# Earlier per-head preparation units, a split restore of the residual, and regrouped R and Y accumulation in the chunk loop

A Trainium2 kernel in raw Bass, reviewed for correctness before it was run.

## The reference

~~~python
import math
import jax, jax.numpy as jnp
from jax import lax
import numpy as np
D_MODEL = 1024
BATCH = 1
SEQ = 1024
DEPTH = 1
DEC_BATCH = 8
DEC_SEQ = 1
PAST_LEN = 2048
PAGE_SIZE = 128
RW_HEADS = 8
RW_HEAD = 64
RW_WIDTH = RW_HEADS * RW_HEAD
DECAY_LORA = 64
AAA_LORA = 64
GATE_LORA = 128
RW_COLS = 3 * RW_WIDTH + DECAY_LORA + AAA_LORA + GATE_LORA
RW_GN_EPS = 1e-5 * RW_HEAD * RW_HEAD
DA_HEADS = 4
DA_QK = 64
DA_V = 2 * DA_QK
DA_QK_WIDTH = 2 * DA_HEADS * DA_QK
DA_V_WIDTH = DA_HEADS * DA_V
DA_COLS = 2 * DA_QK_WIDTH + DA_V_WIDTH
GATE_COLS = 2 * D_MODEL
IN_COLS = RW_COLS + DA_COLS + GATE_COLS
D_FF = 128 * ((8 * D_MODEL // 3 + 127) // 128)
ROPE_THETA = 10000.0
Q_BLOCK = 128
NORM_EPS = 1e-6
F32 = jnp.float32
kernel_name = "rwkv7_diffattn_macaron_hybrid_step"
def rms_norm(x, g):
    xf = x.astype(F32)
    y = xf * lax.rsqrt(jnp.mean(jnp.square(xf), axis=-1, keepdims=True) + NORM_EPS)
    return (y * g.astype(F32)).astype(x.dtype)
def swiglu(x, w_up, w_down):
    gate, up = jnp.split(x @ w_up, 2, axis=-1)
    return (jax.nn.silu(gate) * up) @ w_down
def rope(x, pos):
    half = x.shape[-1] // 2
    inv = ROPE_THETA ** (-jnp.arange(half, dtype=F32) / half)
    ang = pos.astype(F32)[:, None] * inv[None, :]
    cos = jnp.cos(ang)[:, None, :]
    sin = jnp.sin(ang)[:, None, :]
    xf = x.astype(F32)
    x1, x2 = xf[..., :half], xf[..., half:]
    return jnp.concatenate([x1 * cos - x2 * sin, x2 * cos + x1 * sin], axis=-1).astype(x.dtype)
def diff_attn_core(q, k, v, q_pos, k_pos, lam):
    b, tq = q.shape[:2]
    tk = k.shape[1]
    s = jnp.einsum("bqhd,bkhd->bhqk", q, k).astype(F32) * (DA_QK ** -0.5)
    s = jnp.where(k_pos[None, :] <= q_pos[:, None], s, -jnp.inf)
    p = jax.nn.softmax(s, axis=-1).reshape(b, DA_HEADS, 2, tq, tk)
    w = p[:, :, 0] - lam * p[:, :, 1]
    return jnp.einsum("bhqk,bkhd->bqhd", w.astype(v.dtype), v)
def diff_attn_prompt(q, k, v, lam):
    b, s = q.shape[:2]
    nb = s // Q_BLOCK
    pos = jnp.arange(s, dtype=jnp.int32)
    qb = q.reshape(b, nb, Q_BLOCK, 2 * DA_HEADS, DA_QK).swapaxes(0, 1)
    pb = pos.reshape(nb, Q_BLOCK)
    out = lax.map(lambda a: diff_attn_core(a[0], k, v, a[1], pos, lam), (qb, pb))
    return out.swapaxes(0, 1).reshape(b, s, DA_HEADS, DA_V)
def diff_attn_sample(q, k_new, v_new, cache_k, cache_v, page_table, lam):
    t = q.shape[1]
    n_past = page_table.shape[1] * PAGE_SIZE
    q_pos = n_past + jnp.arange(t, dtype=jnp.int32)
    k_pos = jnp.arange(n_past + t, dtype=jnp.int32)
    def one(args):
        qi, ki, vi, pt = args
        kp = cache_k[pt].reshape(n_past, 2 * DA_HEADS, DA_QK)
        vp = cache_v[pt].reshape(n_past, DA_HEADS, DA_V)
        kk = jnp.concatenate([kp, ki.astype(kp.dtype)], axis=0)
        vv = jnp.concatenate([vp, vi.astype(vp.dtype)], axis=0)
        return diff_attn_core(qi[None], kk[None], vv[None], q_pos, k_pos, lam)[0].astype(qi.dtype)
    return lax.map(one, (q, k_new, v_new, page_table))
def wkv7_scan(state0, r, w, k, v, a, b):
    def step(S, inp):
        r_t, w_t, k_t, v_t, a_t, b_t = inp
        Sa = jnp.einsum("bhij,bhj->bhi", S, a_t)
        S = S * w_t[:, :, None, :] + Sa[..., None] * b_t[:, :, None, :] + v_t[..., None] * k_t[:, :, None, :]
        return S, jnp.einsum("bhij,bhj->bhi", S, r_t)
    xs = tuple(t.swapaxes(0, 1) for t in (r, w, k, v, a, b))
    S, ys = lax.scan(step, state0, xs)
    return ys.swapaxes(0, 1), S
def rwkv7_branch(z, z_last, wkv0, lp):
    bsz, t, _ = z.shape
    z_prev = jnp.concatenate([z_last[:, None, :].astype(z.dtype), z[:, :-1]], axis=1)
    zm = z + (z_prev - z) * lp["rw_mu"]
    o1 = RW_WIDTH
    o4 = 3 * RW_WIDTH + DECAY_LORA
    r, k, v, wd, ad, gd = jnp.split(zm, [o1, 2 * o1, 3 * o1, o4, o4 + AAA_LORA], axis=-1)
    w_log = -jax.nn.softplus(-(lp["rw_w0"] + jnp.tanh(wd) @ lp["rw_w2"]).astype(F32)) - 0.5
    decay = jnp.exp(-jnp.exp(w_log))
    a = jax.nn.sigmoid(lp["rw_a0"] + ad @ lp["rw_a2"])
    g = jax.nn.sigmoid(gd) @ lp["rw_g2"]
    heads = lambda u: u.reshape(bsz, t, RW_HEADS, RW_HEAD).astype(F32)
    kk = heads(k * lp["rw_k_k"])
    kk = kk / jnp.maximum(jnp.linalg.norm(kk, axis=-1, keepdims=True), 1e-12)
    k = k * (1.0 + (a - 1.0) * lp["rw_k_a"])
    rh, kh, vh, ah = heads(r), heads(k), heads(v), heads(a)
    y, wkv = wkv7_scan(wkv0.astype(F32), rh, heads(decay), kh, vh, -kk, kk * ah)
    mu = jnp.mean(y, axis=-1, keepdims=True)
    var = jnp.mean(jnp.square(y - mu), axis=-1, keepdims=True)
    y = (y - mu) * lax.rsqrt(var + RW_GN_EPS)
    y = y * lp["rw_ln_w"].astype(F32).reshape(RW_HEADS, RW_HEAD) + lp["rw_ln_b"].astype(F32).reshape(RW_HEADS, RW_HEAD)
    y = y + jnp.sum(rh * kh * lp["rw_r_k"].astype(F32), axis=-1, keepdims=True) * vh
    y = y.reshape(bsz, t, RW_WIDTH).astype(z.dtype) * g
    return y, wkv.astype(wkv0.dtype), z[:, -1]
def decoder_layer(x, pos, wkv0, z_last, attend, lp, lam_init):
    bsz, t, _ = x.shape
    x = x + 0.5 * swiglu(rms_norm(x, lp["ffn1_norm"]), lp["ffn1_up"], lp["ffn1_down"])
    h = rms_norm(x, lp["mix_norm"])
    proj = h @ lp["w_in"]
    z_rw, q, k, v, gates = jnp.split(
        proj, [RW_COLS, RW_COLS + DA_QK_WIDTH, RW_COLS + 2 * DA_QK_WIDTH, RW_COLS + DA_COLS], axis=-1)
    y_a, wkv, z_new = rwkv7_branch(z_rw, z_last, wkv0, lp)
    q = rope(q.reshape(bsz, t, 2 * DA_HEADS, DA_QK), pos)
    k = rope(k.reshape(bsz, t, 2 * DA_HEADS, DA_QK), pos)
    v = v.reshape(bsz, t, DA_HEADS, DA_V)
    o = attend(q, k, v)
    o = rms_norm(o, lp["da_subln"].reshape(DA_HEADS, DA_V)) * (1.0 - lam_init)
    y_b = o.reshape(bsz, t, DA_V_WIDTH)
    g_a, g_b = jnp.split(jax.nn.sigmoid(gates + lp["gate_bias"]), 2, axis=-1)
    merged = g_a * (y_a @ lp["w_proj_a"]) + g_b * (y_b @ lp["w_proj_b"])
    x = x + merged @ lp["w_out"]
    x = x + 0.5 * swiglu(rms_norm(x, lp["ffn2_norm"]), lp["ffn2_up"], lp["ffn2_down"])
    return x, k, v, wkv, z_new
def setup_inputs(seed: int = 0) -> dict:
    key = jax.random.key(seed)
    ks = iter(jax.random.split(key, 64))
    nrm = lambda shape, s=1.0: jax.random.normal(next(ks), shape, F32) * s
    L = DEPTH
    n_pages = PAST_LEN // PAGE_SIZE
    n_phys = (DEC_BATCH * n_pages * 5) // 4
    perm = jax.random.permutation(next(ks), n_phys)
    page_table = perm[: DEC_BATCH * n_pages].reshape(DEC_BATCH, n_pages).astype(jnp.int32)
    return {
        "x_prompt": nrm((BATCH, SEQ, D_MODEL)),
        "x_sample": nrm((DEC_BATCH, DEC_SEQ, D_MODEL)),
        "cache_k": nrm((L, n_phys, PAGE_SIZE, 2 * DA_HEADS, DA_QK)),
        "cache_v": nrm((L, n_phys, PAGE_SIZE, DA_HEADS, DA_V)),
        "state_wkv": nrm((L, DEC_BATCH, RW_HEADS, RW_HEAD, RW_HEAD), 0.5),
        "state_shift": nrm((L, DEC_BATCH, RW_COLS)),
        "page_table": page_table,
        "ffn1_norm": 1.0 + nrm((L, D_MODEL), 0.05),
        "ffn1_up": nrm((L, D_MODEL, 2 * D_FF), D_MODEL ** -0.5),
        "ffn1_down": nrm((L, D_FF, D_MODEL), D_FF ** -0.5),
        "mix_norm": 1.0 + nrm((L, D_MODEL), 0.05),
        "w_in": nrm((L, D_MODEL, IN_COLS), D_MODEL ** -0.5),
        "gate_bias": nrm((L, GATE_COLS), 0.01),
        "rw_mu": jax.random.uniform(next(ks), (L, RW_COLS), F32),
        "rw_w0": -0.5 + nrm((L, RW_WIDTH), 0.3),
        "rw_w2": nrm((L, DECAY_LORA, RW_WIDTH), 0.1 * DECAY_LORA ** -0.5),
        "rw_a0": nrm((L, RW_WIDTH), 0.1),
        "rw_a2": nrm((L, AAA_LORA, RW_WIDTH), 0.1 * AAA_LORA ** -0.5),
        "rw_g2": nrm((L, GATE_LORA, RW_WIDTH), GATE_LORA ** -0.5),
        "rw_k_k": 0.85 + nrm((L, RW_WIDTH), 0.05),
        "rw_k_a": 1.0 + nrm((L, RW_WIDTH), 0.05),
        "rw_r_k": nrm((L, RW_HEADS, RW_HEAD), 0.1),
        "rw_ln_w": 1.0 + nrm((L, RW_WIDTH), 0.05),
        "rw_ln_b": nrm((L, RW_WIDTH), 0.01),
        "da_lq1": nrm((L, DA_QK), 0.1),
        "da_lk1": nrm((L, DA_QK), 0.1),
        "da_lq2": nrm((L, DA_QK), 0.1),
        "da_lk2": nrm((L, DA_QK), 0.1),
        "da_subln": 1.0 + nrm((L, DA_V_WIDTH), 0.05),
        "w_proj_a": nrm((L, RW_WIDTH, D_MODEL), RW_WIDTH ** -0.5),
        "w_proj_b": nrm((L, DA_V_WIDTH, D_MODEL), DA_V_WIDTH ** -0.5),
        "w_out": nrm((L, D_MODEL, D_MODEL), D_MODEL ** -0.5),
        "ffn2_norm": 1.0 + nrm((L, D_MODEL), 0.05),
        "ffn2_up": nrm((L, D_MODEL, 2 * D_FF), D_MODEL ** -0.5),
        "ffn2_down": nrm((L, D_FF, D_MODEL), D_FF ** -0.5),
        "final_norm": 1.0 + nrm((D_MODEL,), 0.05),
    }
def reference(x_prompt, x_sample, cache_k, cache_v, state_wkv, state_shift, page_table,
              ffn1_norm, ffn1_up, ffn1_down, mix_norm, w_in, gate_bias,
              rw_mu, rw_w0, rw_w2, rw_a0, rw_a2, rw_g2, rw_k_k, rw_k_a, rw_r_k, rw_ln_w, rw_ln_b,
              da_lq1, da_lk1, da_lq2, da_lk2, da_subln, w_proj_a, w_proj_b, w_out,
              ffn2_norm, ffn2_up, ffn2_down, final_norm):
    bp, sp = x_prompt.shape[:2]
    bs, ts = x_sample.shape[:2]
    n_past = page_table.shape[1] * PAGE_SIZE
    pos_p = jnp.arange(sp, dtype=jnp.int32)
    pos_s = n_past + jnp.arange(ts, dtype=jnp.int32)
    hp, hs = x_prompt, x_sample
    kp_l, vp_l, wp_l, zp_l = [], [], [], []
    ks_l, vs_l, ws_l, zs_l = [], [], [], []
    for l in range(DEPTH):
        lp = dict(ffn1_norm=ffn1_norm[l], ffn1_up=ffn1_up[l], ffn1_down=ffn1_down[l],
                  mix_norm=mix_norm[l], w_in=w_in[l], gate_bias=gate_bias[l],
                  rw_mu=rw_mu[l], rw_w0=rw_w0[l], rw_w2=rw_w2[l], rw_a0=rw_a0[l], rw_a2=rw_a2[l],
                  rw_g2=rw_g2[l], rw_k_k=rw_k_k[l], rw_k_a=rw_k_a[l], rw_r_k=rw_r_k[l],
                  rw_ln_w=rw_ln_w[l], rw_ln_b=rw_ln_b[l], da_subln=da_subln[l],
                  w_proj_a=w_proj_a[l], w_proj_b=w_proj_b[l], w_out=w_out[l],
                  ffn2_norm=ffn2_norm[l], ffn2_up=ffn2_up[l], ffn2_down=ffn2_down[l])
        lam_init = 0.8 - 0.6 * math.exp(-0.3 * l)
        lam = (jnp.exp(jnp.sum(da_lq1[l].astype(F32) * da_lk1[l].astype(F32)))
               - jnp.exp(jnp.sum(da_lq2[l].astype(F32) * da_lk2[l].astype(F32))) + lam_init)
        ck, cv = cache_k[l], cache_v[l]
        attend_p = lambda q, k, v, lam=lam: diff_attn_prompt(q, k, v, lam)
        attend_s = lambda q, k, v, lam=lam, ck=ck, cv=cv: diff_attn_sample(q, k, v, ck, cv, page_table, lam)
        hp, kp, vp, wp, zp = decoder_layer(
            hp, pos_p, jnp.zeros((bp, RW_HEADS, RW_HEAD, RW_HEAD), hp.dtype),
            jnp.zeros((bp, RW_COLS), hp.dtype), attend_p, lp, lam_init)
        hs, k_s, v_s, w_s, z_s = decoder_layer(
            hs, pos_s, state_wkv[l], state_shift[l], attend_s, lp, lam_init)
        kp_l.append(kp); vp_l.append(vp); wp_l.append(wp); zp_l.append(zp)
        ks_l.append(k_s); vs_l.append(v_s); ws_l.append(w_s); zs_l.append(z_s)
    y_prompt = rms_norm(hp, final_norm)
    y_sample = rms_norm(hs, final_norm)
    k_prompt, v_prompt = jnp.stack(kp_l), jnp.stack(vp_l)
    wkv_prompt, shift_prompt = jnp.stack(wp_l), jnp.stack(zp_l)
    k_sample, v_sample = jnp.stack(ks_l), jnp.stack(vs_l)
    wkv_sample, shift_sample = jnp.stack(ws_l), jnp.stack(zs_l)
    return (y_prompt, y_sample, k_prompt, v_prompt, wkv_prompt, shift_prompt,
            k_sample, v_sample, wkv_sample, shift_sample)
_drawn_inputs = setup_inputs
def setup_inputs(seed=0):
    import zlib
    import numpy as np
    out = dict(_drawn_inputs(seed))
    spreads = {}
    factors = {'gate_bias': 8.0,
     'rw_w2': 4.6,
     'rw_k_k': 36.398,
     'rw_ln_w': 4.221,
     'rw_ln_b': 29.877,
     'da_lq1': 8.0,
     'da_lk1': 8.0,
     'da_subln': 2.884,
     'ffn2_norm': 3.083}
    for name, (base, spread) in spreads.items():
        noise = np.random.default_rng([zlib.crc32(name.encode()), seed]).standard_normal(out[name].shape)
        drawn = base * np.exp(spread * noise) if base else spread * noise
        out[name] = __import__('jax').numpy.asarray(drawn.astype(out[name].dtype))
    for name, factor in factors.items():
        out[name] = (out[name] * factor).astype(out[name].dtype)
    return out
~~~

## The kernel before

This version passed the check below.

Parts that the change does not touch are left out, as marked.

~~~python
import concourse.bass as bass
from concourse import mybir
from concourse.alu_op_type import AluOpType as ALU
from contextlib import ExitStack
import math
import numpy as np
F32 = mybir.dt.float32
F32R = mybir.dt.float32r
I32 = mybir.dt.int32
ACT = mybir.ActivationFunctionType
AX = mybir.AxisListType.X
ds = bass.ds
P = 128
D = 1024
KT = D // P
NP = 1024
NS = 8
NT = NP + NS
NCH = 3
CH = NT // NCH
FT = 22
GROUP = 8
RW = 512
RW_COLS = 3 * RW + 256
ZT = RW_COLS // P
HP = 4
QT0, VT0, GT0 = ZT, ZT + 2 * HP, ZT + 3 * HP
GT = 2 * KT
C = 128
NC = NP // C
MID = C // 2
PAGES = 16
PAGE = 128
N_PHYS = 160
EPS = 1e-6
GN_EPS = 1e-5 * 64 * 64
LAM_INIT = 0.8 - 0.6 * math.exp(0.0)
SCALE = 64 ** -0.5
LOGDECAY = -math.exp(-0.5)
LEVELS = 6
PARAMS = [("ffn1_norm", 8), ("mix_norm", 8), ("ffn2_norm", 8), ("final_norm", 8), ("gate_bias", 16),
          ("rw_mu", ZT), ("rw_w0", 4), ("rw_a0", 4), ("rw_k_k", 4), ("rw_k_a", 4), ("rw_r_k", 4),
          ("rw_ln_w", 4), ("rw_ln_b", 4), ("da_subln", 4)]
ROW = {}
NROWS = 0
# ... lines 46 to 50 left out
CONST_COLS = [("ident", 128), ("ones", 128), ("block_ones", 128), ("top_ones", 128), ("bottom_ones", 128),
              ("causal", 128), ("ident_stack", 64), ("strict_neg", 128), ("strict", 128), ("incl", 128),
              ("pair_ts_neg", 128), ("pair_st", 128)] + [(f"level{l}", 128) for l in range(LEVELS)]
LOOP_CONSTS = "strict_neg"
CONST_AT = {}
NCONST = 0
# ... lines 57 to 72 left out
    put("strict_neg", (s < t) * -1.0)
    put("strict", (s < t) * 1.0)
    put("incl", (s <= t) * 1.0)
    put("pair_ts_neg", ((s // 2 == t // 2) & (s > t)) * -1.0)
    put("pair_st", ((s // 2 == t // 2) & (s < t)) * 1.0)
    for l in range(LEVELS):
        half = 2 << l
        put(f"level{l}", ((s // (2 * half) == t // (2 * half)) & (s // half % 2 == 0) & (t // half % 2 == 1)) * 1.0)
    pos = np.concatenate([np.arange(NP), np.full(NS, PAGES * PAGE)]).astype(np.float32)
    inv = (np.float32(10000.0) ** (-np.arange(32, dtype=np.float32) / np.float32(32))).astype(np.float32)
    ang = (pos[None, :] * inv[r % 32][:, None]).astype(np.float32)
    sign = np.where(r % 64 < 32, 1.0, -1.0).astype(np.float32)[:, None]
    rot = np.stack([np.cos(ang), np.sin(ang) * sign], 1).astype(np.float32)
    fresh = np.broadcast_to((np.arange(NP) % C != MID).astype(np.float32), (P, NP)).copy()
    return table, rot, fresh
UNITS = ZT + GT
GROUPS_OF = [0 if n == 0 else 2 if n in (15, 20, 26) else 1 for n in range(UNITS)]
HALF_OF = [n for n in range(UNITS) for _ in range(GROUPS_OF[n])]
PREP_AT = [5, 11, 17, 23]
SIDE = sorted([(1, 3, "rows", 0, 0), (1, 4, "rows", 1, 0), (2, 1, "self", 0, 0), (15, 3, "z_rows", 0, 0)]
              + [(HALF_OF[4 * b], 6, "q", b, 0) for b in range(NS)]
              + [(u + part, 1 + 3 * j, ("w", "a", "kk", "back")[part], h, j)
                 for h, u in enumerate(PREP_AT) for part in range(4) for j in range(1 if part == 2 else 3)])
NSIDE = len(SIDE)
SIDE_AT = {}
for _i, _piece in enumerate(SIDE):
    SIDE_AT[_piece[2:]] = _i + 1
LINES = [
    [("x_loaded0", 16), ("k_back", 16)], [("x_loaded1", 16), ("q_back", 16)], [("x_loaded2", 16), ("cum_back0", 16)],
    [("x_loaded3", 16), ("cum_back1", 16)], [("x_loaded4", 16), ("state_loaded", 16 * NS)],
    [("x_loaded5", 16), ("g2_loaded", 16)], [("x_loaded6", 16), ("gd_back", 16)], [("x_loaded7", 16), ("lora_loaded", 32)],
    [("x_saved", 16 * KT), ("gate_saved0", 8 * GT)], [("params_loaded2", 16 * len(PARAMS)), ("gate_saved1", 8 * GT)],
    [("rotary_loaded", 16), ("v_stored", 32)], [("q_saved", 16 * HP), ("kk_back", 16 * HP)],
    [("k_saved", 16 * HP), ("b_back", 16 * HP)], [("k_stored0", 16 * HP), ("kp_back", 16 * HP)],
    [("k_stored1", 16 * HP), ("r_back", 16 * HP)], [("row_stored", 32), ("v_back", 16 * HP)],
    [("pages_loaded", 16), ("masks_loaded", 16)], [("z_rows_stored", 32), ("wkv_stored", 16)],
    [("state_stored", 16 * NS), ("x_back", 16)],
    [("x_moved0", 9), ("kv_moved0", 8), ("probs_made", 64), ("ck_t1_moved", 96), ("y_sq", HP)],
    [("x_moved1", 9), ("kv_moved1", 8), ("w_lo_moved", 32), ("ck_p", 16), ("y_root", HP)],
    [("x_high", 9), ("side_moved", NSIDE), ("o_moved", 32), ("ck_tok_moved", 24), ("ya_high", HP)],
    [("x_squared", 9), ("lam_exp", 1), ("z_act", 2), ("s_exp", 2), ("osum_moved", NS), ("ck_r_moved0", NC), ("yb_high", HP)],
    [("rstd_moved", 3), ("kk_scaled", HP), ("o_sq", HP), ("ck_u_moved0", NC), ("merge_high", KT)],
    [("kk_sq", HP), ("ck_y_out", NC), ("y_moved1", 4)], [("o_root", 1)],
    [("tok_clear", 1), ("par_moved", 2), ("lam_prod", 1), ("x_scaled", 9), ("rope_done", 8), ("z_place", ZT), ("neg_max", 32),
     ("ck_lt", 16), ("row_diag", 5 * HP), ("yb_full", HP), ("merge_full", KT), ("y_moved0", 5)],
    [("x_low", 9), ("vsam_made", HP), ("z_last", ZT), ("w_ready", 32), ("ck_l_read", 16), ("state_new", HP), ("yb_split", HP),
     ("merged", KT)],
    [("ksam_made", 1), ("s_self_prod", 1), ("s_max_part", 1), ("s_shifted", 2), ("s_sum_part", 1),
     ("s_weights", 2), ("o_sample", NS), ("o_mean", 1), ("ck_x", 16), ("wkv_made", 1), ("y_centred", HP)],
    [("q_diag", NS), ("w_hi_moved", 16), ("ck_ak", 16), ("y_var", HP)],
    [("wsam_made", HP), ("ck_arb", 16), ("bonus_prod", HP)], [("run_made", HP), ("ck_x_level", 80), ("y_final", HP)],
    [("kk_made", HP), ("ck_y_level", 96), ("ya_split", HP), ("merge_a_free", KT)], [("z_mixed", ZT), ("ck_r_moved1", NC)],
    [("norm_inverse", HP), ("ck_u_moved1", NC)],
    [("x_trans", 18), ("kv_trans", 16), ("scores_done", 32), ("ck_gram", 24), ("rows_made", HP), ("o_spread", HP), ("y_trans", 9)],
    [("par_trans", 1), ("rstd_rows", 2), ("lam_sums", 1), ("s_sum", 1),
# ... lines 128 to 135 left out
PRIMED = {
# ... lines 137 to 139 left out
class Events(dict):
# ... lines 141 to 153 left out
    def make(self, name):
        return self.ctx.enter_context(self.nc.semaphore("s_" + name))
# ... lines 156 to 160 left out
def build(nc, A):
    ctx = ExitStack()
    with ctx:
        ev = Events(nc, ctx)
        base = (nc.sbuf_base + 63) // 64 * 64
        TILE = NT * 4
# ... lines 167 to 181 left out
        T = at("tmp", 2 * NT)[:, :].rearrange("p (s n) -> p s n", n=NT)
# ... lines 183 to 212 left out
        X = tiles("x_res", 0, KT)
        H = [tiles("h_hi", 8, KT, F32R), tiles("h_lo", 16, KT, F32R)]
        G = [tiles("ff_hi", 24, GROUP, F32R), tiles("ff_lo", 32, GROUP, F32R)]
# ... lines 216 to 219 left out
        Q = tiles("q_rot", 0, HP)
# ... lines 221 to 227 left out
        SC = cols("score_sums", 34, 1024)
# ... lines 229 to 251 left out
        CUM = tiles("cum_y", 4, HP)
# ... lines 253 to 259 left out
        def work(n):
            for p in pools:
                if p[1] + n <= p[0].shape[1]:
                    p[1] += n
                    return p[0][:, p[1] - n:p[1]]
            assert False, "the chunk loop's buffers are full"
        def per_head(n, count):
            return [work(HP * n).rearrange("p (h n) -> p h n", h=HP) for _ in range(count)]
        LTs, btm, Xs, Ys, T1s, arbs = [per_head(C, 2) for _ in range(6)]
        akx = [work(HP * 2 * C).rearrange("p (h a t) -> p h a t", h=HP, a=2) for _ in range(2)]
        ar = [work(HP * 2 * C).rearrange("p (h a t) -> p h a t", h=HP, a=2) for _ in range(2)]
        bts, kts = [per_head(C, 2) for _ in range(2)]
        vtok, ktok, btok = per_head(C, 3)
        Pinv, = per_head(C, 1)
        Pb, = per_head(C + 1, 1)
        Rs, Us = [work(2 * HP * 64).rearrange("p (x h j) -> p x h j", x=2, h=HP) for _ in range(2)]
        Ss = per_head(64, 2)
        cumx = cum.rearrange("p (c n) -> p c n", c=NC)
        CUMX = [CUM[:, h, :].rearrange("p (c n) -> p c n", c=NC) for h in range(HP)]
# ... lines 279 to 284 left out
        YA = [tiles("ya_hi", 16, HP, F32R), tiles("ya_lo", 20, HP, F32R)]
        YB = [tiles("yb_hi", 8, HP, F32R), tiles("yb_lo", 12, HP, F32R)]
        M = [tiles("merged_hi", 32, KT, F32R), tiles("merged_lo", 24, KT, F32R)]
        gring = tiles("gate_ring", 4, 4).rearrange("p (s a) n -> p s a n", a=2)
        yout = [cols(f"y_out{s}", 24 + s, D) for s in range(4)]
        x_save = nc.dram_tensor("x_save", (KT, P, NT), F32).ap()
        g_save = nc.dram_tensor("gate_save", (GT, P, NT), F32).ap()
        q_save, k_save, r_save, v_save, kk_save, b_save, kp_save, cum_save = [
            nc.dram_tensor(name + "_save", (HP, P, NT), F32).ap()
            for name in ("q", "k", "r", "v", "kk", "b", "kp", "cum")]
        gd_save = nc.dram_tensor("gd_save", (P, NT), F32).ap()
        PS = ctx.enter_context(nc.psum_tensor("ps", [P, 8, 512], F32))
# ... lines 297 to 311 left out
        GROUPS = [(0, 8), (8, 8), (16, 6)]
        PAIRS_FFN = FT + len(GROUPS) * KT // 2
        AT_QK = PAIRS_FFN
        AT_V = AT_QK + HP
        AT_Z = AT_V + HP // 2
        AT_GATES = AT_Z + ZT // 2
        AT_MERGE = AT_GATES + GT // 2
        ZPAIRS = ZT // 2
        Z_ORDER = [12, 13, 4, 5, 6, 7, 0, 1, 2, 3, 8, 9, 10, 11]
        def side_of(n):
            return [(i,) + piece[1:] for i, piece in enumerate(SIDE) if piece[0] == n]
        def groups_of(n):
            return [f for f in range(4 * NS) if HALF_OF[f] == n]
# ... lines 325 to 333 left out
        AT_OUT = AT_MERGE + KT // 2
        AT_FFN2 = AT_OUT + KT // 2
        NORMS = [("mix_norm", rmix), ("ffn2_norm", rstd), ("final_norm", rstd)]
        LAST1, LAST2 = PAIRS_FFN - KT // 2, AT_FFN2 + PAIRS_FFN - KT // 2
        def loop(eng, n, body, end=False):
            if n - end > 0:
                with eng.Fori(0, n - end) as i:
                    body(i, False)
            if end:
                body(n - 1, True)
# ... lines 344 to 347 left out
        def over_heads(a):
            return a.unsqueeze(1).broadcast_to([a.shape[0], HP, a.shape[1]])
        halves = (slice(0, 64), slice(64, 128))
        def turned(t):
            n = P if t < 8 else NS
# ... lines 353 to 359 left out
        STEPS = 8 * HP
        FILL_STEP = [s for s in range(HP, STEPS) for _ in range(2 if s >= STEPS - HP else 1)]
        def level(c, l, x):
            return c * (2 * LEVELS) + (2 * l + x + 1)
        L_PS, ABA_PS, ABR_PS = [[ps4(b + x, 0, C) for x in range(2)] for b in (0, 2, 0)]
        AK_PS = [PS[:, 4 + 2 * x:6 + 2 * x, :].rearrange("p b (h n) -> p (b h) n", h=2) for x in range(2)]
        T1_PS, DX_PS, DY_PS = [[ps4(b + x, 0, C) for x in range(2)] for b in (2, 4, 0)]
        TOK_PS = [ps4(6, 0, C), ps4(7, 0, C), ps4(6, 0, C)]
        R_PS, U_PS = [[ps4(b + x) for x in range(2)] for b in (6, 2)]
        DS_PS = ps4(4)
        Y_PS = [ps4(5, 0, C), ps4(0, 0, C)]
        VIEW_SC = SC.rearrange("p (b g m) -> p b g m", b=NS, g=PAGES)
        VIEW_W = Wp.rearrange("p (b g h) -> p b g h", b=NS, g=PAGES)
        block = ctx.enter_context(nc.Block())
        @block.sync
        def _(sp):
# ... lines 376 to 385 left out
            def ffn_loads(first, up, down, done=0):
                for j0, n in GROUPS:
                    with sp.Fori(0 if j0 else done, n) as i:
                        for s in range(2):
                            load_unit(s, i + first, wsrc[up][:, :, ds((i + (j0 + s * FT)) * P, P)])
                    first += n
                    with sp.Fori(0, KT // 2) as i:
                        for s in range(2):
                            load_unit(s, i + first, wsrc[down][:, j0:j0 + n, ds((i * 2 + s) * P, P)], n)
                    first += KT // 2
            def w_loads(first, name, tile, n):
                with sp.Fori(0, n // 2) as i:
                    for s in range(2):
                        load_unit(s, i + first, wsrc[name][:, :, ds((i * 2 + (tile + s)) * P, P)])
# ... lines 400 to 441 left out
            sp.dma_start(gd, gd_save).then_inc(ev["gd_back"], 16)
            sp.wait_ge(*ev.at("state_stored", 16 * NS))
            with sp.Fori(0, KT // 2) as i:
                for s in range(2):
                    load_unit(s, i + AT_MERGE, wsrc["w_proj_a"][:, :, ds((i * 2 + s) * P, P)],
# ... lines 447 to 456 left out
        def _(pool):
            for name, n in PARAMS[HP:]:
                pool.dma_start(prow[ROW[name]:ROW[name] + n, :], rows(name)).then_inc(ev["params_loaded2"], 16)
            for i, name in enumerate(("da_lq1", "da_lq2", "da_lk1", "da_lk2")):
                r = ROW["lambda"] + i // 2
                pool.dma_start(prow[r:r + 1, (i % 2) * 64:(i % 2) * 64 + 64], A[name])\
# ... lines 463 to 465 left out
            for k in range(KT):
                pool.wait_ge(*ev.at(f"psum_free{k % 2}", LAST1 + k // 2 + 1))
                pool.dma_start(x_save[k], X[:, k, :]).then_inc(ev["x_saved"], 16)
            pool.dma_start(rot, A["const_rotary"]).then_inc(ev["rotary_loaded"], 16)
            for h in range(HP):
# ... lines 471 to 497 left out
            for n in range(UNITS):
# ... lines 499 to 509 left out
                for h in range(HP):
                    if PREP_AT[h] + 4 == n:
                        pool.wait_ge(*ev.at("cum_made", 2 * h + 2))
                        pool.dma_start(cum_save[h], cum).then_inc(ev["prep_stored"], 16)
# ... lines 514 to 563 left out
                    if l == 0:
                        for x in range(2):
                            nc.gpsimd.tensor_tensor(Ys[x], LTs[x], over_heads(K("pair_st")), ALU.mult).then_inc(ev["ck_y_pair"], 1)
                        for x in range(2):
                            pool.wait_ge(*ev.at("ck_y_pair", 2 * c + x + 1))
                            nc.gpsimd.tensor_tensor(Ys[x], Ys[x], over_heads(K("ident")), ALU.add).then_inc(ev["ck_y_first"], 1)
                    if l == 2 and c + 1 < NC:
                        products(c + 1)
            pool.wait_ge(*ev.at("wkv_made", 1))
            pool.dma_start(A["wkv_prompt"][0, 0].rearrange("(h two) i j -> i h two j", two=2),
                           wfin[0:64].rearrange("i h (two j) -> i h two j", two=2)).then_inc(ev["wkv_stored"], 16)
            pool.wait_ge(*ev.at("state_new", HP))
            for b in range(NS):
                pool.dma_start(A["wkv_sample"][0, b].rearrange("(h two) i j -> (two i) h j", two=2), St[:, :, b, :])\
                    .then_inc(ev["state_stored"], 16)
            pool.wait_ge(*ev.at("ya_split", HP))
            pool.wait_ge(*ev.at("gate_saved0", 16 * (GT // 2)))
            pool.wait_ge(*ev.at("gate_saved1", 16 * (GT // 2)))
            with pool.Fori(0, KT // 2) as i:
                for s in range(2):
                    pool.wait_ge(*ev.at(f"psum_free{s}", i + AT_MERGE))
                    for a in range(2):
                        pool.dma_start(gring[:, s, a, :],
                                       g_save[ds(i * 2 + (s + a * KT), 1)].rearrange("a p n -> (a p) n"))\
                            .then_inc(ev[f"gates_back{s}"], 16)
            pool.wait_ge(*ev.at("merged", KT))
            pool.wait_ge(*ev.at("x_saved", 16 * KT))
            pool.dma_start(X, x_save.rearrange("k p n -> p k n")).then_inc(ev["x_back"], 16)
            for name, n in (("v_stored", 2), ("k_stored0", HP), ("k_stored1", HP), ("row_stored", 2),
                            ("z_rows_stored", 2), ("wkv_stored", 1), ("state_stored", NS)):
                pool.wait_ge(*ev.at(name, 16 * n))
        @block.scalar
        def _(act):
            sc = nc.scalar
            def split(s, c):
                act.wait_ge(*ev.at(f"w_loaded{s}", (c + 1) * 32))
                act.wait_ge(*ev.at(f"unit_done{s}", c))
                sc.activation(whi[s], stg[s], ACT.Copy).then_inc(ev[f"w_high{s}"], 1)
            for name, n in PARAMS[0:HP]:
                act.dma_start(prow[ROW[name]:ROW[name] + n, :], rows(name)).then_inc(ev["params_loaded"], 16)
            act.dma_start(srow[0:NS * ZT, :], A["state_shift"][0].rearrange("b (m p) -> (b m) p", p=P))\
                .then_inc(ev["params_loaded"], 16)
            for t in range(10):
                n = P if t < 8 else NS
                if t < 9:
                    for half in range(2):
# ... lines 610 to 647 left out
            def ffn(first, pairs, m):
                for gi, (j0, n) in enumerate(GROUPS):
                    def up(i, head=False):
                        c = i + first
                        if first or not head:
# ... lines 653 to 661 left out
                    if gi == 0:
                        up(0, True)
                    with act.Fori(1 if gi == 0 else 0, n) as i:
                        up(i)
                    first += n
# ... lines 667 to 752 left out
            for n in range(UNITS):
# ... lines 754 to 764 left out
                for h in range(HP):
                    if PREP_AT[h] == n:
                        squares(h)
                    if PREP_AT[h] + 4 == n:
                        factors(h)
                for piece in side_of(n + 1):
                    side_move(*piece)
                for h in range(HP):
                    if PREP_AT[h] + 1 == n:
                        late_sums(h)
            act.wait_ge(*ev.at("wsam_made", HP))
# ... lines 776 to 830 left out
            for c in range(NC):
                move(c, 0, vtok)
                for l in range(LEVELS):
                    for x in range(2):
# ... lines 835 to 842 left out
                act.wait_ge(*ev.at("ck_r", 2 * c + 1))
                sc.activation(Rs[:, 0], R_PS[0], ACT.Copy).then_inc(ev["ck_r_moved0"], 1)
                act.wait_ge(*ev.at("ck_u", 2 * c + 1))
                sc.activation(Us[:, 0], U_PS[0], ACT.Copy, scale=-1.0).then_inc(ev["ck_u_moved0"], 1)
                act.wait_ge(*ev.at("ck_y", c + 1))
                for x in range(2):
# ... lines 849 to 883 left out
        def _(dve):
# ... lines 885 to 936 left out
            def ffn(first, pairs, m):
                for gi, (j0, n) in enumerate(GROUPS):
                    def up(i, head=False):
                        c = i + first
                        if first or not head:
# ... lines 942 to 987 left out
            for u in range(3 * HP):
                s, h = u % 2, u % HP
                split((u + 1) % 2, AT_QK + (u + 1) // 2)
                if u == 0:
                    norm_end(0)
                    dve.wait_ge(*ev.at("rotary_loaded", 16))
                    for a in range(2):
                        in_turn(v.tensor_tensor(rot[:, a, :], rot[:, a, :], rmix, ALU.mult))
                    dve.wait_ge(*ev.at("x_saved", 16 * KT))
                dve.wait_ge(*ev.at(f"unit_done{s}", AT_QK + u // 2 + 1))
                if u < 2 * HP:
# ... lines 999 to 1058 left out
            for n in range(UNITS):
# ... lines 1060 to 1088 left out
                for h in range(HP):
                    if PREP_AT[h] == n:
                        decay_sums(h)
                    if PREP_AT[h] + 1 == n:
                        inverse_norms(h)
                    if PREP_AT[h] + 3 == n:
                        unit_keys(h)
            smx = smaxp.rearrange("p (b m) -> p b m", b=NS)
# ... lines 1097 to 1172 left out
            for c in range(NC):
# ... lines 1174 to 1180 left out
                for x in range(2):
                    in_turn(v.tensor_tensor(akx[x], AK_PS[x].rearrange("p h (a t) -> p h a t", a=2), both, ALU.mult)
                            .then_inc(ev["ck_ak"], 1))
                dve.wait_ge(*ev.at("ck_gram", 3 * c + 3))
                for x in range(2):
                    in_turn(v.tensor_tensor(arbs[x], ABR_PS[x], over_heads(K("incl")), ALU.mult).then_inc(ev["ck_arb"], 1))
                for l in range(LEVELS):
                    for x in range(2):
# ... lines 1189 to 1192 left out
                dve.wait_ge(*ev.at("ck_r", 2 * c + 2))
                in_turn(v.tensor_copy(Rs[:, 1], R_PS[1]).then_inc(ev["ck_r_moved1"], 1))
                dve.wait_ge(*ev.at("ck_u", 2 * c + 2))
                in_turn(v.tensor_scalar(Us[:, 1], U_PS[1], -1.0, None, ALU.mult).then_inc(ev["ck_u_moved1"], 1))
                dve.wait_ge(*ev.at("ck_ds", c + 1))
                new = Ss[(c + 1) % 2]
# ... lines 1199 to 1207 left out
            for h in range(HP):
                for n, vec in enumerate((KKn[:, h, NP:NT], wsam[:, h, :], Bf[:, h, NP:NT], Kf[:, h, NP:NT], Rf[:, h, NP:NT])):
                    in_turn(v.tensor_tensor(dg[:, n], K("ident_stack").unsqueeze(1).broadcast_to([P, NS, 64]),
                                    vec.unsqueeze(2).broadcast_to([P, NS, 64]), ALU.mult).then_inc(ev["row_diag"], 1))
                dve.wait_ge(*ev.at("rows_made", h + 1))
                row = [PS[:, n, :].rearrange("p (b j) -> p b j", b=NS) for n in range(5)]
                S = St[:, h]
# ... lines 1215 to 1245 left out
            for h in range(HP + 1):
# ... lines 1247 to 1250 left out
                if h:
                    dve.wait_ge(*ev.at("yb_high", h))
                    in_turn(v.tensor_tensor(YB[1][:, h - 1, :], T[:, (h - 1) % 2, :], YB[0][:, h - 1, :].bitcast(F32), ALU.subtract)\
                        .then_inc(ev["yb_split"], 1))
            split(0, AT_MERGE)
            def merge(i, end):
                for s in range(2):
                    split(1 - s, i + (AT_MERGE + s))
                    dve.wait_ge(*ev.at(f"gates_back{s}", i * 32 + 32))
                    m = i * 2 + s
                    ga, gb = gring[:, s, 0, :], gring[:, s, 1, :]
                    dve.wait_ge(*ev.at("merge_high", m))
                    dve.wait_ge(*ev.at("merge_a", m + 1))
                    in_turn(v.tensor_tensor(ch3(T[:, 0, :]), ch3(ga), dense[0], ALU.mult).then_inc(ev["merge_a_free"], 1))
                    dve.wait_ge(*ev.at(f"unit_done{s}", i + (AT_MERGE + 1)))
                    in_turn(v.tensor_tensor(ch3(T[:, 1, :]), ch3(gb), dense[1], ALU.mult).then_inc(ev[f"psum_free{s}"], 1))
                    dve.wait_ge(*ev.at(f"psum_free{s}", i + (AT_MERGE + 1)))
                    in_turn(v.tensor_tensor(T[:, 0, :], T[:, 0, :], T[:, 1, :], ALU.add).then_inc(ev["merge_full"], 1))
                    dve.wait_ge(*ev.at("merge_high", m + 1))
                    in_turn(v.tensor_tensor(flat(M[1][:, ds(m, 1), :]), T[:, 0, :], flat(M[0][:, ds(m, 1), :]).bitcast(F32),
                                    ALU.subtract).then_inc(ev["merged"], 1))
            loop(dve, KT // 2, merge, False)
            dve.wait_ge(*ev.at("x_back", 16))
            for k in range(KT):
                s = k % 2
                split(1 - s, AT_OUT + (k + 1) // 2)
                dve.wait_ge(*ev.at(f"unit_done{s}", AT_OUT + k // 2 + 1))
                in_turn(v.tensor_tensor(ch3(X[:, k, :]), ch3(X[:, k, :]), dense[s], ALU.add).then_inc(ev[f"psum_free{s}"], 1))
                x_final(1, k)
            ffn(AT_FFN2, FT, 2)
            dve.wait_ge(*ev.at("tok_summed", 1))
            in_turn(v.tensor_scalar(tok[:, 0:8], PS[:, 6, 0:8], 1.0 / D, EPS, ALU.mult, ALU.add).then_inc(ev["tok_mean"], 1))
            in_turn(v.tensor_scalar(tok[0:NS, 8:9], PS[0:NS, 6, 8:9], 1.0 / D, EPS, ALU.mult, ALU.add)\
                .then_inc(ev["tok_mean"], 1))
            dve.wait_ge(*ev.at("tok_root", 2))
            in_turn(v.reciprocal(tok, tok).then_inc(ev["tok_done"], 1))
            dve.wait_ge(*ev.at("tok_done", 2))
            for t in range(0, 9, 2):
                n = P if t < 8 else NS
                dve.wait_ge(*ev.at("y_trans", t + 1))
                if t >= 4:
                    dve.wait_ge(*ev.at(f"y_stored{t % 4}", 16 * (t // 4)))
                b = 1024 * (t % 3)
                in_turn(v.tensor_scalar(yout[t % 4][0:n, :], PSf[0:n, b:b + 1024], tok[0:n, t:t + 1], None, ALU.mult)\
                    .then_inc(ev["y_moved0"], 1))
        @block.tensor
        def _(pe):
            ev.prime(pe, "tensor")
            mm = nc.tensor.matmul
            def product(s, R, nk, k0=0, w0=0, norm=None, pairs=None, sides=(), ready=None):
                for k in range(nk):
# ... lines 1302 to 1310 left out
                    if pairs is not None and k in (0, nk - 1):
                        pe.wait_ge(*ev.at("ff_low", pairs if k else pairs - 1))
                    for n, (w, r) in enumerate(((whi, R[0]), (whi, R[1]), (wlo, R[0]))):
                        for j in range(NCH):
                            last = mm(dense[s][:, j], w[w0][:, k0 + k, :], r[:, k, j * CH:(j + 1) * CH],
# ... lines 1316 to 1344 left out
            def third(s, j):
                for k in range(KT):
                    for n, (w, r) in enumerate(((whi, H[0]), (whi, H[1]), (wlo, H[0]))):
                        last = mm(dense[s][:, j], w[s][:, k, :], r[:, k, j * CH:(j + 1) * CH],
                                  start=(k == 0 and n == 0), stop=(k == KT - 1 and n == 2))
# ... lines 1350 to 1384 left out
            def ffn(first, pairs):
                for gi, (j0, n) in enumerate(GROUPS):
                    if gi == 0 and first:
                        first_units(first, 1)
                    with pe.Fori(1 if gi == 0 else 0, n) as i:
                        for s in range(2):
                            unit(s, i + first, H)
# ... lines 1392 to 1394 left out
                    unit(1, first, G, n)
                    with pe.Fori(1, KT // 2) as i:
                        for s in range(2):
                            unit(s, i + first, G, n)
# ... lines 1399 to 1432 left out
            def side_piece(i, k, kind, a, j):
# ... lines 1434 to 1452 left out
                if kind in ("w", "a"):
                    if kind == "w" and a == 0 and j == 0:
                        pe.wait_ge(*ev.at("lora_loaded", 32))
                        pe.wait_ge(*ev.at("z_act", 1))
                    q = halves[kind == "a"]
                    last = mm(out[:, 0:CH], lw2[q, a * P:(a + 1) * P], zwa[q, third], start=True, stop=True)
                if kind == "kk":
# ... lines 1460 to 1463 left out
                if kind == "back":
                    pe.wait_ge(*ev.at("norm_inverse", a + 1))
                    for t in range(3 * j, 3 * j + 3):
                        b = token_tile(t)
                        n = b.stop - b.start
                        for x, q in enumerate(halves):
                            last = mm(out[q, (t - 3 * j) * P:(t - 3 * j) * P + n],
                                      kktok[0:n, 2 * t + x:2 * t + x + 1].broadcast_to([n, 64]), K("ident")[0:n, 0:n],
# ... lines 1472 to 1502 left out
            def scores(step):
# ... lines 1504 to 1506 left out
                for m in range(2):
                    q = halves[m]
                    for j in range(0, n, 512):
                        w = min(512, n - j)
# ... lines 1511 to 1556 left out
            for c in range(NC):
                art, bt, kt = ar[c % 2], bts[c % 2], kts[c % 2]
                now = slice(c * C, (c + 1) * C)
                if c:
# ... lines 1561 to 1563 left out
                for h in range(HP):
                    for x, q in enumerate(halves):
                        mm(L_PS[x][:, h], art[q, h, 0, :], bt[q, h, :], start=True, stop=True)
                for h in range(HP):
                    for x, q in enumerate(halves):
                        last = mm(ABA_PS[x][:, h], bt[q, h, :], art[q, h, 0, :], start=True, stop=True)
                last.then_inc(ev["ck_gram"], 1)
                pe.wait_ge(*ev.at("ck_kt", c + 1))
                pe.wait_ge(*ev.at("ck_rt", c + 1))
                pe.wait_ge(*ev.at("ck_s", c + 1))
                for h in range(HP):
                    for x, q in enumerate(halves):
                        last = mm(AK_PS[x][:, h], kt[q, h, :], art[q, h].rearrange("p a t -> p (a t)"), start=True, stop=True)
                last.then_inc(ev["ck_gram"], 1)
                pe.wait_ge(*ev.at("ck_l_read", 2 * c + 2))
                for h in range(HP):
                    for x, q in enumerate(halves):
                        last = mm(ABR_PS[x][:, h], bt[q, h, :], art[q, h, 1, :], start=True, stop=True)
                last.then_inc(ev["ck_gram"], 1)
                def turn(k, src):
# ... lines 1584 to 1588 left out
                for l in range(LEVELS):
# ... lines 1590 to 1600 left out
                    if l == 1:
                        pe.wait_ge(*ev.at("ck_tok_moved", 3 * c + 1))
                        turn(2, bt)
                    for x in range(2):
                        pe.wait_ge(*ev.at("ck_t1_moved", level(c, l, x)))
                        if l == 0:
                            pe.wait_ge(*ev.at("ck_y_first", 2 * c + x + 1))
                            pe.wait_ge(*ev.at("ck_arb", 2 * c + x + 1))
                        else:
                            pe.wait_ge(*ev.at("ck_y_level", level(c, l - 1, x)))
                        if l < LEVELS - 1:
                            for h in range(HP):
                                mm(DX_PS[x][:, h], Ys[x][:, h], T1s[x][:, h], start=True, stop=True)
                        for h in range(HP):
                            last = mm(DY_PS[x][:, h], T1s[x][:, h], Ys[x][:, h], start=True, stop=True)
                        last.then_inc(ev["ck_d"], 1)
                old = Ss[c % 2]
                pe.wait_ge(*ev.at("ck_tok_moved", 3 * c + 3))
                for x, q in enumerate(halves):
                    for h in range(HP):
                        mm(R_PS[x][:, h], art[q, h, 0, :], old[q, h, :], start=True, stop=False)
                        last = mm(R_PS[x][:, h], akx[x][:, h, 0, :], vtok[:, h, x * 64:(x + 1) * 64], start=False, stop=True)
                    last.then_inc(ev["ck_r"], 1)
                for x in range(2):
                    pe.wait_ge(*ev.at("ck_y_level", level(c, LEVELS - 1, x)))
                    pe.wait_ge(*ev.at(f"ck_r_moved{x}", c + 1))
                    for h in range(HP):
                        last = mm(U_PS[x][:, h], Ys[x][:, h], Rs[:, x, h, :], start=True, stop=True)
                    last.then_inc(ev["ck_u"], 1)
                for x, q in enumerate(halves):
                    pe.wait_ge(*ev.at(f"ck_u_moved{x}", c + 1))
                    for h in range(HP):
                        mm(DS_PS[q, h], ktok[:, h, q], vtok[:, h, q], start=True, stop=False)
                        last = mm(DS_PS[q, h], btok[:, h, q], Us[:, x, h, :], start=False, stop=True)
                last.then_inc(ev["ck_ds"], 1)
                for x, q in enumerate(halves):
                    for h in range(HP):
                        mm(Y_PS[x][q, h], old[q, h, :], art[q, h, 1, :], start=True, stop=False)
                        mm(Y_PS[x][q, h], vtok[:, h, q], akx[x][:, h, 1, :], start=False, stop=False)
                        last = mm(Y_PS[x][q, h], Us[:, x, h, :], arbs[x][:, h], start=False, stop=True)
                last.then_inc(ev["ck_y"], 1)
            pe.wait_ge(*ev.at("ck_s", NC + 1))
            for h in range(HP):
                last = nc.tensor.transpose(ps4(6, 0, P)[0:64, h], Ss[NC % 2][:, h], K("ident"))
            last.then_inc(ev["wkv_trans"], 1)
            pe.wait_ge(*ev.at("ck_y_out", NC))
            pe.wait_ge(*ev.at("wkv_made", 1))
            for h in range(HP):
                pe.wait_ge(*ev.at("row_diag", 5 * h + 5))
                if h:
                    pe.wait_ge(*ev.at("state_new", h))
                for n in range(5):
                    last = mm(PS[:, n, :], K("block_ones"), dg[:, n].rearrange("p b j -> p (b j)"), start=True, stop=True)
                last.then_inc(ev["rows_made"], 1)
            pe.wait_ge(*ev.at("state_new", HP))
            pe.wait_ge(*ev.at("g2_loaded", 16))
            pe.wait_ge(*ev.at("gd_back", 16))
            pe.wait_ge(*ev.at("ck_y_out", NC))
# ... lines 1659 to 1675 left out
            pe.wait_ge(*ev.at("ya_split", HP))
            def merge(i, head=False):
                for s in range(2):
                    m = i * 2 + s
# ... lines 1680 to 1683 left out
                    if head and s == 0:
                        pe.wait_ge(*ev.at("yb_split", HP))
                    pe.wait_ge(*ev.at(f"psum_free{1 - s}", i + (AT_MERGE + s)))
                    product(1, YB, HP, HP, s).then_inc(ev[f"unit_done{s}"], 1)
            merge(0, True)
            with pe.Fori(1, KT // 2) as i:
                merge(i)
            pe.wait_ge(*ev.at("merge_a_free", KT))
# ... lines 1692 to 1708 left out
_INS = ["x_prompt", "x_sample", "cache_k", "cache_v", "state_wkv", "state_shift", "page_table",
# ... lines 1710 to 1713 left out
_OUTS = [("y_prompt", (1, NP, D)), ("y_sample", (NS, 1, D)),
# ... lines 1715 to 1718 left out
def kernel(**inputs):
    import numpy as _np
    import concourse.bacc as _bacc
    from concourse import mybir as _mybir
    from concourse.bass_utils import run_bass_kernel_spmd as _run
    nc = _bacc.Bacc("TRN2", target_bir_lowering=False, num_devices=1)
    arrays, A = {}, {}
    for name in _INS:
        a = _np.ascontiguousarray(inputs[name])
        arrays["in_" + name] = a
        A[name] = nc.dram_tensor("in_" + name, a.shape, _mybir.dt.from_np(a.dtype), kind="ExternalInput").ap()
    for name, a in zip(("const_table", "const_rotary", "const_fresh"), shape_constants()):
        arrays[name] = _np.ascontiguousarray(a)
        A[name] = nc.dram_tensor(name, a.shape, F32, kind="ExternalInput").ap()
    for name, shape in _OUTS:
        A[name] = nc.dram_tensor("out_" + name, shape, F32, kind="ExternalOutput").ap()
# ... lines 1735 to 1738 left out
~~~

## The change

The change shortens three stretches of the kernel. Each head's decay and key preparation starts one unit earlier. The residual `X` is restored in two halves, so tiles 0 to 3 come back while the merge still runs and only tiles 4 to 7 wait for the gate ring. In the chunk loop the R and Y products are issued so that the two 64-row halves alternate on the PE array, with one accumulation group per PSUM bank, opened at the first head and closed at the last.

~~~diff
--- before.py
+++ after.py
@@ -87,9 +87,9 @@
     return table, rot, fresh
 UNITS = ZT + GT
 GROUPS_OF = [0 if n == 0 else 2 if n in (15, 20, 26) else 1 for n in range(UNITS)]
 HALF_OF = [n for n in range(UNITS) for _ in range(GROUPS_OF[n])]
-PREP_AT = [5, 11, 17, 23]
+PREP_AT = [4, 10, 16, 22]
 SIDE = sorted([(1, 3, "rows", 0, 0), (1, 4, "rows", 1, 0), (2, 1, "self", 0, 0), (15, 3, "z_rows", 0, 0)]
               + [(HALF_OF[4 * b], 6, "q", b, 0) for b in range(NS)]
               + [(u + part, 1 + 3 * j, ("w", "a", "kk", "back")[part], h, j)
                  for h, u in enumerate(PREP_AT) for part in range(4) for j in range(1 if part == 2 else 3)])
@@ -105,9 +105,9 @@
     [("rotary_loaded", 16), ("v_stored", 32)], [("q_saved", 16 * HP), ("kk_back", 16 * HP)],
     [("k_saved", 16 * HP), ("b_back", 16 * HP)], [("k_stored0", 16 * HP), ("kp_back", 16 * HP)],
     [("k_stored1", 16 * HP), ("r_back", 16 * HP)], [("row_stored", 32), ("v_back", 16 * HP)],
     [("pages_loaded", 16), ("masks_loaded", 16)], [("z_rows_stored", 32), ("wkv_stored", 16)],
-    [("state_stored", 16 * NS), ("x_back", 16)],
+    [("state_stored", 16 * NS), ("x_back", 32)],
     [("x_moved0", 9), ("kv_moved0", 8), ("probs_made", 64), ("ck_t1_moved", 96), ("y_sq", HP)],
     [("x_moved1", 9), ("kv_moved1", 8), ("w_lo_moved", 32), ("ck_p", 16), ("y_root", HP)],
     [("x_high", 9), ("side_moved", NSIDE), ("o_moved", 32), ("ck_tok_moved", 24), ("ya_high", HP)],
     [("x_squared", 9), ("lam_exp", 1), ("z_act", 2), ("s_exp", 2), ("osum_moved", NS), ("ck_r_moved0", NC), ("yb_high", HP)],
@@ -578,18 +578,23 @@
                     .then_inc(ev["state_stored"], 16)
             pool.wait_ge(*ev.at("ya_split", HP))
             pool.wait_ge(*ev.at("gate_saved0", 16 * (GT // 2)))
             pool.wait_ge(*ev.at("gate_saved1", 16 * (GT // 2)))
-            with pool.Fori(0, KT // 2) as i:
+            def gate_pair(i):
                 for s in range(2):
                     pool.wait_ge(*ev.at(f"psum_free{s}", i + AT_MERGE))
                     for a in range(2):
                         pool.dma_start(gring[:, s, a, :],
                                        g_save[ds(i * 2 + (s + a * KT), 1)].rearrange("a p n -> (a p) n"))\
                             .then_inc(ev[f"gates_back{s}"], 16)
+            gate_pair(0)
+            pool.wait_ge(*ev.at("x_saved", 16 * KT))
+            pool.wait_ge(*ev.at("yb_split", HP))
+            pool.dma_start(X[:, 0:4, :], x_save[0:4].rearrange("k p n -> p k n")).then_inc(ev["x_back"], 16)
+            with pool.Fori(1, KT // 2) as i:
+                gate_pair(i)
             pool.wait_ge(*ev.at("merged", KT))
-            pool.wait_ge(*ev.at("x_saved", 16 * KT))
-            pool.dma_start(X, x_save.rearrange("k p n -> p k n")).then_inc(ev["x_back"], 16)
+            pool.dma_start(X[:, 4:8, :], x_save[4:8].rearrange("k p n -> p k n")).then_inc(ev["x_back"], 16)
             for name, n in (("v_stored", 2), ("k_stored0", HP), ("k_stored1", HP), ("row_stored", 2),
                             ("z_rows_stored", 2), ("wkv_stored", 1), ("state_stored", NS)):
                 pool.wait_ge(*ev.at(name, 16 * n))
         @block.scalar
@@ -1269,12 +1274,13 @@
                     dve.wait_ge(*ev.at("merge_high", m + 1))
                     in_turn(v.tensor_tensor(flat(M[1][:, ds(m, 1), :]), T[:, 0, :], flat(M[0][:, ds(m, 1), :]).bitcast(F32),
                                     ALU.subtract).then_inc(ev["merged"], 1))
             loop(dve, KT // 2, merge, False)
-            dve.wait_ge(*ev.at("x_back", 16))
             for k in range(KT):
                 s = k % 2
                 split(1 - s, AT_OUT + (k + 1) // 2)
+                if k % 4 == 0:
+                    dve.wait_ge(*ev.at("x_back", 16 * (k // 4 + 1)))
                 dve.wait_ge(*ev.at(f"unit_done{s}", AT_OUT + k // 2 + 1))
                 in_turn(v.tensor_tensor(ch3(X[:, k, :]), ch3(X[:, k, :]), dense[s], ALU.add).then_inc(ev[f"psum_free{s}"], 1))
                 x_final(1, k)
             ffn(AT_FFN2, FT, 2)
@@ -1615,12 +1621,14 @@
                             last = mm(DY_PS[x][:, h], T1s[x][:, h], Ys[x][:, h], start=True, stop=True)
                         last.then_inc(ev["ck_d"], 1)
                 old = Ss[c % 2]
                 pe.wait_ge(*ev.at("ck_tok_moved", 3 * c + 3))
-                for x, q in enumerate(halves):
+                for h in range(HP):
+                    for x, q in enumerate(halves):
+                        mm(R_PS[x][:, h], art[q, h, 0, :], old[q, h, :], start=(h == 0), stop=False)
+                for x in range(2):
                     for h in range(HP):
-                        mm(R_PS[x][:, h], art[q, h, 0, :], old[q, h, :], start=True, stop=False)
-                        last = mm(R_PS[x][:, h], akx[x][:, h, 0, :], vtok[:, h, x * 64:(x + 1) * 64], start=False, stop=True)
+                        last = mm(R_PS[x][:, h], akx[x][:, h, 0, :], vtok[:, h, x * 64:(x + 1) * 64], start=False, stop=(h == HP - 1))
                     last.then_inc(ev["ck_r"], 1)
                 for x in range(2):
                     pe.wait_ge(*ev.at("ck_y_level", level(c, LEVELS - 1, x)))
                     pe.wait_ge(*ev.at(f"ck_r_moved{x}", c + 1))
@@ -1632,13 +1640,17 @@
                     for h in range(HP):
                         mm(DS_PS[q, h], ktok[:, h, q], vtok[:, h, q], start=True, stop=False)
                         last = mm(DS_PS[q, h], btok[:, h, q], Us[:, x, h, :], start=False, stop=True)
                 last.then_inc(ev["ck_ds"], 1)
-                for x, q in enumerate(halves):
-                    for h in range(HP):
-                        mm(Y_PS[x][q, h], old[q, h, :], art[q, h, 1, :], start=True, stop=False)
+                for h in range(HP):
+                    for x, q in enumerate(halves):
+                        mm(Y_PS[x][q, h], old[q, h, :], art[q, h, 1, :], start=(h == 0), stop=False)
+                for h in range(HP):
+                    for x, q in enumerate(halves):
                         mm(Y_PS[x][q, h], vtok[:, h, q], akx[x][:, h, 1, :], start=False, stop=False)
-                        last = mm(Y_PS[x][q, h], Us[:, x, h, :], arbs[x][:, h], start=False, stop=True)
+                for h in range(HP):
+                    for x, q in enumerate(halves):
+                        last = mm(Y_PS[x][q, h], Us[:, x, h, :], arbs[x][:, h], start=False, stop=(h == HP - 1))
                 last.then_inc(ev["ck_y"], 1)
             pe.wait_ge(*ev.at("ck_s", NC + 1))
             for h in range(HP):
                 last = nc.tensor.transpose(ps4(6, 0, P)[0:64, h], Ss[NC % 2][:, h], K("ident"))
~~~

## The check

The check is the build for the chip, then a run in the instruction-level simulator with its race detector on. The run must end, and the outputs must be finite and agree with the reference within bounds. The ways it can end:

A. it passes
B. a data race: two accesses to the same memory (SBUF, PSUM or DRAM) that nothing orders, a PSUM bank conflict among them
C. a semaphore race: a wait that different increments can meet, or an increment or clear that is not ordered with a wait and can change what the wait sees
D. deadlock or hang: instructions wait on each other for ever, whether the build finds the cycle, the simulator stops, or the run times out
E. NaN or inf turns up in an output or on the way
F. wrong values: finite, but they differ from the reference by more than the check allows
G. a read of memory that was never written or still holds another tile's data, or an access out of bounds
H. the build refuses the kernel: no space, an operand or instruction that the hardware rules do not allow, or a check of the builder such as low-precision accumulation
I. the chip stops the program with an error

## The review, before the run

**Accumulation groups.** `R_PS[x]` lies in bank 6+x.
- The first product there has `start=(h == 0)` and covers all 128 partitions, so it clears the bank's written-bits. Heads 1 to 3 then overwrite their own 64 columns, and the `akx` products add.
- The start for x=1 clears bank 7 only.
- `ck_tok_moved, 3 * c + 3` still guards the transposes that used banks 6 and 7.

`Y_PS` is bank 5 on partitions 0–63 and bank 0 on 64–127. One start per bank covers exactly the quadrants written, and each head has its own 128 columns. Alternating row tiles go to different banks. `ck_r` still rises twice per chunk and `ck_y` once. Safe.

**PREP_AT.**
- The piece count stays 4 + 8 + 40 = 52, so `NSIDE` is unchanged.
- Every prep stage is placed relative to `PREP_AT[h]`, and heads stay six units apart.
- Units 4, 10, 16 and 22 give no duplicate (unit, k) pair with the q pieces (units 1, 5, 9, 13, 16, 20, 23, 26 at k=6) or with `z_rows` (15, 3).
- Head 0 needs z tile 12 (unit 0) and k tile 4 (unit 2), both before unit 4.
- PE waits for `z_act`. ACT must produce it before it moves unit 4's pieces at n=3. That line is not shown, but tile 12 comes first. Small deadlock risk.

**Memory of the early restore.**
- `X[:, 0:4]` is tiles 0–3 and `gring` is tiles 4–7, so the two do not overlap.
- The `x_saved` wait now precedes the first read of `x_save`.
- `yb_split, HP` has to cover the last reader of tiles 0–3. That is plausible for attention data, but the layout is partly hidden.
- The second half waits for `merged, KT`, after the last gate read. Safe.
- No wait cycle appears, because `yb_split` comes before any use of `gates_back` on DVE.

**The `x_back` semaphore (least trust).** It shares a line with `state_stored`: base 128, then 32.

The first DMA adds 16 after `yb_split`. The second adds 16 after `merged`. Pool never waits for the first to finish before issuing the second.

DVE waits for `16 * (k // 4 + 1)`, so k=0 waits for 128+16=144. That wait follows DVE's own last `merged` increment, and the same increment releases the second DMA. Nothing therefore orders the second DMA's increments after the k=0 wait.

A DMA's 16 arrives as separate engine completions. If both were in flight together, eight from each half would satisfy 144 with part of `X[:, 0:4]` not yet landed. The Trainium skill's page "DMA: Bandwidth & Descriptors" describes this case: two in-flight DMAs on one semaphore let an intermediate wait pass early, and one queue does not give FIFO completion.

In simulated time the first transfer has the whole merge loop to finish, so values would probably be right. A detector that works from ordering can still object. Elsewhere the kernel gives separately waited transfers their own semaphores: `x_loaded0` to `x_loaded7`, `cum_back0`/`cum_back1`, `gates_back{s}`. The other multi-DMA counts visible here are waited only at the total, or the next DMA is held by a consumer.

**The shared line, second problem.** Before, `x_back` followed `merged`, which needs the `w_proj_a` loads that SP issues after `sp.wait_ge(*ev.at("state_stored", 16 * NS))`. All 128 were therefore in.

Now the first `x_back` DMA follows only `ya_split`, `gate_saved*`, `psum_free{s}` at `AT_MERGE`, `x_saved` and `yb_split`. On DVE, `split(0, AT_MERGE)` comes after the `yb_split` loop. No visible line orders SP's wait before the new increments. 112 from the stores plus 16 from `x_back` would also meet 128. A hidden ACT split placed before `yb_high` could close this.

**Others.** `gate_pair(0)` plus a loop over 1..3 issues the same 16 gate DMAs. The slices have matching shapes and dtype. The arithmetic is unchanged.

Chances: A 21%, B 9%, C 54%, D 6%, E 1%, F 4%, G 2%, H 2%, I 1%.

Forecast: C.

## The result

The version failed with a semaphore race.

~~~text
SemaphoreRace: Pool (I-5026) increments semaphore 118:s_state_stored from 128 to 144 and is not ordered after SP (I-4171)'s wait for it >= 128, which can be met by Pool (I-5007) (incremented it to 16), Pool (I-5008) (incremented it to 32), Pool (I-5009) (incremented it to 48), Pool (I-5010) (incremented it to 64), Pool (I-5011) (incremented it to 80), Pool (I-5012) (incremented it to 96), Pool (I-5013) (incremented it to 112), Pool (I-5014) (incremented it to 128) and also by Pool (I-5008) (incremented it to 32), Pool (I-5009) (incremented it to 48), Pool (I-5010) (incremented it to 64), Pool (I-5011) (incremented it to 80), Pool (I-5012) (incremented it to 96), Pool (I-5013) (incremented it to 112), Pool (I-5014) (incremented it to 128) and this update: on hardware the wait may pass after either.
~~~

## The repair

A later version passed the same check. Against the failing version:

~~~diff
--- before.py
+++ after.py
@@ -99,20 +99,20 @@
     SIDE_AT[_piece[2:]] = _i + 1
 LINES = [
     [("x_loaded0", 16), ("k_back", 16)], [("x_loaded1", 16), ("q_back", 16)], [("x_loaded2", 16), ("cum_back0", 16)],
     [("x_loaded3", 16), ("cum_back1", 16)], [("x_loaded4", 16), ("state_loaded", 16 * NS)],
     [("x_loaded5", 16), ("g2_loaded", 16)], [("x_loaded6", 16), ("gd_back", 16)], [("x_loaded7", 16), ("lora_loaded", 32)],
     [("x_saved", 16 * KT), ("gate_saved0", 8 * GT)], [("params_loaded2", 16 * len(PARAMS)), ("gate_saved1", 8 * GT)],
     [("rotary_loaded", 16), ("v_stored", 32)], [("q_saved", 16 * HP), ("kk_back", 16 * HP)],
     [("k_saved", 16 * HP), ("b_back", 16 * HP)], [("k_stored0", 16 * HP), ("kp_back", 16 * HP)],
     [("k_stored1", 16 * HP), ("r_back", 16 * HP)], [("row_stored", 32), ("v_back", 16 * HP)],
-    [("pages_loaded", 16), ("masks_loaded", 16)], [("z_rows_stored", 32), ("wkv_stored", 16)],
-    [("state_stored", 16 * NS), ("x_back", 32)],
+    [("pages_loaded", 16), ("masks_loaded", 16), ("x_back", 32)], [("z_rows_stored", 32), ("wkv_stored", 16)],
+    [("state_stored", 16 * NS)],
     [("x_moved0", 9), ("kv_moved0", 8), ("probs_made", 64), ("ck_t1_moved", 96), ("y_sq", HP)],
     [("x_moved1", 9), ("kv_moved1", 8), ("w_lo_moved", 32), ("ck_p", 16), ("y_root", HP)],
     [("x_high", 9), ("side_moved", NSIDE), ("o_moved", 32), ("ck_tok_moved", 24), ("ya_high", HP)],
     [("x_squared", 9), ("lam_exp", 1), ("z_act", 2), ("s_exp", 2), ("osum_moved", NS), ("ck_r_moved0", NC), ("yb_high", HP)],
     [("rstd_moved", 3), ("kk_scaled", HP), ("o_sq", HP), ("ck_u_moved0", NC), ("merge_high", KT)],
     [("kk_sq", HP), ("ck_y_out", NC), ("y_moved1", 4)], [("o_root", 1)],
     [("tok_clear", 1), ("par_moved", 2), ("lam_prod", 1), ("x_scaled", 9), ("rope_done", 8), ("z_place", ZT), ("neg_max", 32),
      ("ck_lt", 16), ("row_diag", 5 * HP), ("yb_full", HP), ("merge_full", KT), ("y_moved0", 5)],
     [("x_low", 9), ("vsam_made", HP), ("z_last", ZT), ("w_ready", 32), ("ck_l_read", 16), ("state_new", HP), ("yb_split", HP),
~~~

## Why

**The fault.** Two events share one hardware semaphore by this entry of `LINES`: `[("state_stored", 16 * NS), ("x_back", 32)]`. `state_stored` uses the values up to 16 × 8 = 128, and `x_back` counts on from there. SP waits with `sp.wait_ge(*ev.at("state_stored", 16 * NS))`, that is for a value of at least 128. The line is sound if no `x_back` increment can happen before SP has passed that wait.

**Before the change** the only `x_back` DMA stood after `pool.wait_ge(*ev.at("merged", KT))`. The merge multiplies by `w_proj_a`. SP issues those loads after its `state_stored` wait, and ACT's `split` waits for `w_loaded{s}`. So all of `merged` implied that SP was past the wait, and the line could be shared.

**The change** issues the first half of the restore after `gate_pair(0)`, `x_saved` and `yb_split`. None of these depends on the `w_proj_a` loads in the lines shown. DVE's own `split(0, AT_MERGE)` stands after the loop that raises `yb_split`. The chain that ran through `merged` is gone for this DMA.

**The message counts out.** I-5007 to I-5014 are the eight `state_stored` DMAs. After them come three waits (`ya_split`, `gate_saved0`, `gate_saved1`), then `gate_pair(0)` with two waits and four DMAs, then the waits for `x_saved` and `yb_split`. That is eleven instructions, 5015 to 5025, if each call is one instruction. I-5026 is then the first `x_back` DMA, and its step from 128 to 144 agrees.

The second set in the message leaves out I-5007: seven stores give 112, and `x_back` adds 16, which makes 128. SP's wait could therefore pass with one store still outstanding.

**The repair** moves `x_back` to the line `[("pages_loaded", 16), ("masks_loaded", 16), ("x_back", 32)]` and leaves `state_stored` alone on its semaphore. Only the eight stores can now bring that semaphore to 128. This cures the reported race and does not merely silence the check: the seven-plus-one combination no longer exists. Its two new neighbours finish at 32, before the `x_back` range. The passing run supports that their waits are ordered before the early DMA; the lines that order them are left out.

**What the repair leaves in place.** The new `PREP_AT`, the regrouped R and Y products, the move of `gate_pair` and the two-part copy of `X` all stay in the version that passed. So does the DVE wait `16 * (k // 4 + 1)`.

**Not settled.** The two halves of `x_back` still share one count. DVE's wait for the first half follows its own `merged` increments, which release the second half. No visible line orders the second DMA's increments after that wait, yet the check passed. The runs do not show why. A separate semaphore for each half would close the question (not run).

## On a chip

Harm is possible on a chip: the Trainium skill's page "DMA: Bandwidth & Descriptors" says that increments of several DMAs on one semaphore can meet a wait before an earlier DMA has landed, and SP would then start its `w_proj_a` loads with a state store unfinished. Whether those loads overwrite the state being stored depends on a memory layout that is left out, and the stores are issued well ahead of the restore, so a wrong `wkv_sample` would need a late store.

## The review in hindsight

The review chose the right letter, and its "second problem" is the fault the tool reported. The deciding step was to ask what had kept the two events on the line apart: before, "`x_back` followed `merged`, which needs the `w_proj_a` loads that SP issues after" its wait, and the new predecessors of the DMA lack that dependence. The sentence "112 from the stores plus 16 from `x_back` would also meet 128" is the arithmetic of the message.

The ranking did not match the report. The review gave least trust to the wait on the first half of `x_back` and put the shared line second. The repaired version keeps that wait and both DMAs on one count, and it passed, so that place was not what the check rejected. That does not show the concern to be wrong on a chip. For the shared line, the chain through `merged` that had ordered the increment after the wait had visibly been cut.

## What to carry to other kernels

When several events share a semaphore by stacked ranges, each later event relies on every wait of the earlier ones having passed, or on all the earlier increments being in. When a DMA that raises a later range is moved forward, list the waits that still precede it and check whether they imply that every waiter of the earlier events is past, or that all the earlier increments are in. If they imply neither, the new increments can stand in for missing earlier ones, as one restore did here for one of eight stores. A DMA's 16 can arrive in parts, so counting whole DMAs does not rule this out. Move the event to a semaphore of its own, or to one whose earlier waits can be shown to come before it; the repair here chose a different shared line.
